# A change to a kernel

A Trainium2 kernel in raw Bass. Each change is traced through the code before it is run; then its result is given, and at the end why.

## The inputs

From the reference program:

~~~python
D_MODEL = 1024
BATCH = 1
SEQ = 1024
DEPTH = 1
N_MEM = 256
GDN_HEADS = 4
GDN_HEAD_DIM = 128
GDN_CONV = 4
GDN_CHUNK = 64
SWA_HEADS = 8
SWA_HEAD_DIM = 64
DILATED_BRANCHES = ((128, 1), (512, 4), (2048, 16))
SWA_BLOCK = 128
MEM_HEADS = 4
MEM_HEAD_DIM = D_MODEL // MEM_HEADS
D_FF = 2816
EPS = 1e-6
GDN_W = GDN_HEADS * GDN_HEAD_DIM
SWA_W = SWA_HEADS * SWA_HEAD_DIM
MIX_W = GDN_W + SWA_W
IN_SIZES = (GDN_W, GDN_W, GDN_W, GDN_W, GDN_HEADS, GDN_HEADS, SWA_W, SWA_W, SWA_W)
IN_COLS = sum(IN_SIZES)
IN_SPLITS = tuple(int(c) for c in np.cumsum(IN_SIZES)[:-1])
kernel_name = "hybrid_gdn_dilated_alibi_macaron_sandwich"
_drawn_inputs = setup_inputs
def setup_inputs(seed: int = 0) -> dict:
    key = jax.random.key(seed)
    ks = iter(jax.random.split(key, 40))
    nrm = lambda shape, fan_in: jax.random.normal(next(ks), shape, jnp.float32) * (fan_in ** -0.5)
    gain = lambda n: 1.0 + 0.05 * jax.random.normal(next(ks), (DEPTH, n), jnp.float32)
    x = jax.random.normal(next(ks), (BATCH, SEQ, D_MODEL), jnp.float32)
    mem = jax.random.normal(next(ks), (BATCH, N_MEM, D_MODEL), jnp.float32)
    a_log = jnp.log(jax.random.uniform(next(ks), (DEPTH, GDN_HEADS), jnp.float32, 1.0, 16.0))
    dt = jnp.exp(jax.random.uniform(next(ks), (DEPTH, GDN_HEADS), jnp.float32,
                                    np.log(1e-3), np.log(1e-1)))
    dt_bias = dt + jnp.log(-jnp.expm1(-dt))
    return {
        "x": x,
        "mem": mem,
        "ffn1_pre_g": gain(D_MODEL),
        "ffn1_w_gate": nrm((DEPTH, D_MODEL, D_FF), D_MODEL),
        "ffn1_w_up": nrm((DEPTH, D_MODEL, D_FF), D_MODEL),
        "ffn1_w_down": nrm((DEPTH, D_FF, D_MODEL), D_FF),
        "ffn1_post_g": gain(D_MODEL),
        "mix_pre_g": gain(D_MODEL),
        "w_in": nrm((DEPTH, D_MODEL, IN_COLS), D_MODEL),
        "gdn_conv_w": nrm((DEPTH, GDN_CONV, 3 * GDN_W), GDN_CONV),
        "gdn_a_log": a_log,
        "gdn_dt_bias": dt_bias,
        "gdn_norm_g": gain(GDN_HEAD_DIM),
        "w_out": nrm((DEPTH, MIX_W, D_MODEL), MIX_W),
        "mix_post_g": gain(D_MODEL),
        "mem_pre_g": gain(D_MODEL),
        "mem_kv_g": gain(D_MODEL),
        "mem_wq": nrm((DEPTH, D_MODEL, D_MODEL), D_MODEL),
        "mem_wk": nrm((DEPTH, D_MODEL, D_MODEL), D_MODEL),
        "mem_wv": nrm((DEPTH, D_MODEL, D_MODEL), D_MODEL),
        "mem_wo": nrm((DEPTH, D_MODEL, D_MODEL), D_MODEL),
        "mem_post_g": gain(D_MODEL),
        "ffn2_pre_g": gain(D_MODEL),
        "ffn2_w_gate": nrm((DEPTH, D_MODEL, D_FF), D_MODEL),
        "ffn2_w_up": nrm((DEPTH, D_MODEL, D_FF), D_MODEL),
        "ffn2_w_down": nrm((DEPTH, D_FF, D_MODEL), D_FF),
        "ffn2_post_g": gain(D_MODEL),
    }
def setup_inputs(seed=0):
    import zlib
    import numpy as np
    out = dict(_drawn_inputs(seed))
    spreads = {}
    factors = {'ffn2_pre_g': 2.937, 'ffn2_post_g': 4.208}
    for name, (base, spread) in spreads.items():
        noise = np.random.default_rng([zlib.crc32(name.encode()), seed]).standard_normal(out[name].shape)
        drawn = base * np.exp(spread * noise) if base else spread * noise
        out[name] = __import__('jax').numpy.asarray(drawn.astype(out[name].dtype))
    for name, factor in factors.items():
        out[name] = (out[name] * factor).astype(out[name].dtype)
    return out
~~~

## The kernel

This version passes the check below. Parts that the changes do not touch are left out, as marked.

~~~python
from contextlib import ExitStack
import math
import concourse.bass as bass
from concourse import mybir
F32 = mybir.dt.float32
F32R = mybir.dt.float32r
I32 = mybir.dt.int32
ACT = mybir.ActivationFunctionType
ALU = mybir.AluOpType
AXX = mybir.AxisListType.X
P = 128
D = 1024
S = 1024
NMEM = 256
KT = D // P
TOK = 512
HALVES = S // TOK
TT = TOK // P
CH = (6, 6, 6, 4)
F0 = (0, 6, 12, 18)
EPS = 1e-6
GH, GD = 4, 128
AH, AD = 8, 64
# ... lines 24 to 32 left out
NBANK = 4
# ... lines 34 to 61 left out
EV = []
EVC = []
TURNS = {}
# ... lines 65 to 68 left out
        for kind, n, tiles, engines in parts:
# ... lines 70 to 92 left out
PRE_TILES = (2, 4, 4, 4, 4, 4, 4, 4, 4)
# ... lines 94 to 105 left out
BIAS_TICKS = 8
# ... lines 107 to 120 stand in the diff
            t.append(("pair", u // 8 - 1, 0))
        if h and u >= 12 and u % 8 == 4:
            t += [("merge", (u - 12) // 8, k) for k in range(4)]
    if h:
        t += [("idle", 0, 0)] * 4 + [("merge", 3, k) for k in range(4)]
# ... lines 126 to 130 left out
def hybrid_layer(nc, t):
    ctx = ExitStack()
    with ctx:
# ... lines 134 to 143 left out
        def sem(name):
            return ctx.enter_context(nc.semaphore(name))
        K = 1024
# ... lines 147 to 152 left out
        HA = WL + 12 * K
        HC = HA + 32 * K
        OT = HC + 32 * K
        CZ = OT + 16 * K
# ... lines 157 to 166 left out
        ha = (at("ha_hi", [P, KT, TOK], HA, F32R), at("ha_lo", [P, KT, TOK], HA + 16 * K, F32R))
# ... lines 168 to 174 left out
        oT = at("oT", [P, TT, D], OT)
        res_cz = at("res_cz", [P, TT, D], CZ)
        memx = at("memx", [P, TT, D], CZ)
# ... lines 178 to 189 left out
        junk_z = at("junk_z", [P, D], CZ + 20 * K)
# ... lines 191 to 207 left out
        ssq_post = small("ssq_post", [P, 32])
        rs_post = small("rs_post", [P, 32])
        ssq_end = small("ssq_end", [P, 8])
# ... lines 211 to 213 left out
        A = [ctx.enter_context(nc.psum_tensor(f"acc{b}", [P, 512], F32)) for b in range(NBANK)]
        SB = [ctx.enter_context(nc.psum_tensor(f"side{b}", [P, 512], F32)) for b in range(4)]
# ... lines 216 to 218 left out
        q_dram = scratch("q_dram", (HALVES, P, 4, TOK))
# ... lines 220 to 225 left out
        RES = (oT, oT, res_hc, oT, res_cz, res_cz, oT, res_cz)
        R_OF_Q = {3: 0, 4: 1, 5: 2, 6: 3, 7: 4, 8: 5}
        HALF_OF_R = (0, 1, 0, 0, 1, 1, 0, 1)
        XN = (memx, xbuf, xbuf, oT, oT, oT, oT, res_cz, res_cz)
        OPER = (ha, hb, ha, hb, ha, hc, ha, hb, hb)
# ... lines 231 to 237 stand in the diff
            nt = PRE_TILES[q] if q is not None else TT
# ... lines 239 to 245 stand in the diff
        grow_in = sem("grow_in")
# ... lines 247 to 261 left out
        pre_tr = sem("pre_tr")
        pre_hi = sem("pre_hi")
        pre_lo = sem("pre_lo")
        post_ssq = sem("post_ssq")
        post_v = sem("post_v")
        post_rs = sem("post_rs")
        post_x = sem("post_x")
        end_ssq = sem("end_ssq")
        end_fg = sem("end_fg")
        end_sum = sem("end_sum")
# ... lines 272 to 282 left out
        delta = {n: sem("d_" + n) for n in (
            "ab_psum", "ab_sbuf", "ab_exp", "g_ready", "g_sums", "g_spread", "g_exp",
            "tok_major", "squares", "sumsq", "meansq", "roots", "k_decayed", "row_scale", "beta_v", "decay_exp",
            "decay", "decay_scaled", "kk_qk", "A_ready", "qk_decayed", "qk_masked", "T_first",
            "U_psum", "U_sbuf", "A_block", "AU_psum", "AU_sbuf", "UAU_psum", "T_psum", "T_level",
            "U_level", "kS_qS", "state_decayed", "R_ready", "out_decayed", "vnew_psum", "vnew_sbuf", "out_psum",
# ... lines 289 to 295 stand in the diff
            "scores", "neg_max", "probs", "probs_normed", "pT_psum", "pT_sbuf", "out_psum", "out_hi",
# ... lines 297 to 317 left out
        G_, KD, DECAY, A_, QK_, T_, U_, AU, R_, VNEW = 0, 2, 4, 5, 6, 9, 10, 11, 14, 15
# ... lines 319 to 325 left out
        qbT = cT[:, 0:4, :]
# ... lines 327 to 362 left out
        def _(sp):
            g = [0]
            def load(view, src):
# ... lines 366 to 391 left out
            def kv_in():
                cols(t["w_in"], QB0 + 6 * P, 2)
# ... lines 394 to 400 stand in the diff
                sp.dma_start(xbuf[:, k, :], t["x"][0][k * P:(k + 1) * P, :]).then_inc(x_first[k], 16)
            for j in range(2, KT):
                load(cview, wcols(t["mem_wk"], j * P))
# ... lines 404 to 440 left out
        def _(pool):
            job = [None]
            def tick(n=1):
                for _ in range(n):
                    if job[0] is not None:
                        next(job[0], None)
# ... lines 447 to 484 left out
            def roots(ssq, rs, n, own, done):
                pool.tensor_scalar(rs[:, n:n + 1], ssq[:, n:n + 1], 1.0 / D, EPS, ALU.mult, ALU.add).then_inc(own, 1)
                pool.wait_ge(own, n + 1)
                pool.tensor_tensor(rs[:, n:n + 1], rs[:, n:n + 1], half_pow[:, 0:1], ALU.pow).then_inc(done, 1)
            def norm(r, q):
                nt = PRE_TILES[q] if q is not None else TT
                off = 2 if r is not None else 0
                for s in range(norm_ticks(r, q)):
                    if r is not None:
                        if s == 0:
                            pool.dma_start(GROW[r][:], t[POST_GAIN[r]][0].partition_broadcast(P)).then_inc(grow_in, 16)
                        if s < nt:
                            pool.wait_ge(post_ssq, r * TT + s + 1)
                            roots(ssq_post, rs_post, r * TT + s, post_v, post_rs)
                        if 1 <= s <= nt:
                            k = s - 1
                            pool.wait_ge(post_x, r * TT + k + 1)
                            dst = x_dram if r < 6 else t["out"][0]
                            hrow = (HALF_OF_R[r] * TT + k) * P
                            pool.dma_start(dst[hrow:hrow + P, :], xbuf[:, k, :]).then_inc(x_stored[k], 16)
                    if q is not None and off <= s < nt + off:
                        n = PRE_BASE[q] + s - off
                        pool.wait_ge(pre_ssq, n + 1)
# ... lines 508 to 514 stand in the diff
                if r is not None:
                    for k in range(TT):
                        pool.wait_ge(x_stored[k], 16 * (r + 1))
                else:
                    pool.wait_ge(pre_tr, (q + 1) * KT)
                x_load(src, h)
            def bias_job():
                pool.wait_ge(pre_tr, KT)
                pool.iota(lc[:, 0, 0:TOK].bitcast(I32), pattern=[[-1, TOK]], base=TOK - P, channel_multiplier=1).then_inc(attn["distance"], 1)
                pool.iota(lc[:, 0, TOK:BW].bitcast(I32), pattern=[[-4, LB]], base=TOK, channel_multiplier=4).then_inc(attn["distance"], 1)
                for _ in range(BIAS_TICKS):
                    yield
            def biases():
                pool.wait_ge(attn["log_count"], TT)
# ... lines 529 to 591 left out
            def mixer(h):
# ... lines 593 to 599 left out
                for what, l, k in MIXER[h]:
                    n = h * TT + l
                    if what == "chunk":
# ... lines 603 to 618 left out
                        elif k == 3:
                            pool.wait_ge(delta["kS_qS"], n + 1)
                            pool.tensor_tensor(state[:], state[:], bc_h(sm[:, 5, cs]), ALU.mult).then_inc(delta["state_decayed"], 1)
                            pool.wait_ge(delta["qk_decayed"], n + 1)
# ... lines 623 to 630 left out
                    elif what == "load" and l == 0:
                        pool.wait_ge(delta["gated"], (h + 1) * TT)
                        if h == 0:
# ... lines 634 to 642 stand in the diff
                        u = l
# ... lines 644 to 651 left out
                    yield
# ... lines 653 to 662 stand in the diff
            keep(pool.affine_select(out=ident[:], in_=ident[:], compare_op=ALU.not_equal, fill=1.0,
# ... lines 664 to 696 left out
            mix_job = mixer(1)
# ... lines 698 to 703 left out
            for n in range(6):
                if n:
                    qkv_store(1, n - 1)
                tick(2)
            qkv_store(1, 5)
            finish()
# ... lines 710 to 718 stand in the diff
                tick(2)
# ... lines 720 to 723 left out
            job[0] = mix_job
# ... lines 725 to 728 left out
            pool.wait_ge(pre_tr, 8 * KT)
# ... lines 730 to 738 left out
            pool.wait_ge(pre_tr, 9 * KT)
# ... lines 740 to 745 left out
            def end_store(k):
                pool.wait_ge(post_x, 7 * TT + k + 1)
# ... lines 748 to 757 stand in the diff
                    end_store(k - 1)
# ... lines 759 to 762 left out
        def _(pe):
# ... lines 764 to 766 left out
            def tick():
                if job[0] is not None:
                    next(job[0], None)
# ... lines 770 to 773 left out
                job[0] = None
# ... lines 775 to 784 stand in the diff
                    pe.wait_ge(acc_act if e == "a" else acc_dve, c)
            def emptied(n):
                pe.wait_ge(acc_act, EVC[n][0])
                pe.wait_ge(acc_dve, EVC[n][1])
            def cgran(op, sub, n=TOK, m=P):
# ... lines 790 to 795 left out
                out = A[BANK[i] % NBANK][0:m, 0:n]
                for k in range(KT):
                    pe.matmul(out, hi[:, k, 0:m], xh[:, k, 0:n], start=(k == 0), stop=False)
                    pe.matmul(out, hi[:, k, 0:m], xl[:, k, 0:n], start=False, stop=False)
                    done = pe.matmul(out, lo[:, k, 0:m], xh[:, k, 0:n], start=False, stop=(k == KT - 1))
                    if k == KT - 1:
# ... lines 802 to 810 stand in the diff
                    pe.wait_ge(w_lo_ok, i + 1)
                    if act0 is not None:
                        pe.wait_ge(act_lo_ok, act0 + 2 * j + 2)
                    for tt in range(tiles):
                        if j == 0:
                            bank_free(BANK[i] + tt)
                        out = A[(BANK[i] + tt) % NBANK][:]
                        ts = slice(tt * P, (tt + 1) * P)
                        for k in range(2):
                            kk = 2 * j + k
                            pe.matmul(out, xh[:, kk, ts], hi[:, k, :], start=(kk == 0), stop=False)
                            pe.matmul(out, xl[:, kk, ts], hi[:, k, :], start=False, stop=False)
                            done = pe.matmul(out, xh[:, kk, ts], lo[:, k, :], start=False, stop=(kk == 2 * n - 1))
                        if j == n - 1 or tt == tiles - 1:
                            done.then_inc(pe_done, 1)
                        if any(c and c[-1] == tt for c in CUTS[tiles, sub]):
                            tick()
                    if any(not c for c in CUTS[tiles, sub]):
                        tick()
# ... lines 830 to 849 left out
            def ready(q):
                pe.wait_ge(pre_lo, (q + 1) * KT)
            def norm(r, q):
                for _ in range(norm_ticks(r, q)):
                    yield
                if q is None:
                    return
                nt = PRE_TILES[q]
# ... lines 858 to 870 stand in the diff
                    yield
            def mixer(h):
                def tok(n, l, b):
                    for hd in range(GH):
                        tr = pe.transpose(SB[b][:, hd * P:(hd + 1) * P], chunk_of(l, b)[:, hd, :], ident[:])
                    tr.then_inc(delta["tok_major"], 1)
                def output_tr(n, l):
                    pe.wait_ge(delta["out_normed"], n + 1)
                    for hd in range(GH):
                        tr = pe.transpose(SB[3][:, hd * P:(hd + 1) * P], chunk_of(l, 2)[:, hd, :], ident[:])
                    tr.then_inc(delta["outT_psum"], 1)
                def chunk(l, k):
                    n = h * TT + l
                    v, s = (k - LEVEL0) // 2, 2 ** ((k - LEVEL0) // 2 + 1) if k >= LEVEL0 else 0
                    if k == 0:
                        if l:
                            pe.wait_ge(delta["out_sbuf"], n)
# ... lines 888 to 916 left out
                    elif k == 3:
                        pe.wait_ge(delta["T_first"], n + 1)
                        for hd in range(GH):
                            hs = slice(hd * P, (hd + 1) * P)
                            tr = pe.transpose(SB[0][:, hs], arena[:, T_, hs], ident[:])
                        tr.then_inc(delta["U_psum"], 1)
                    elif k < LEVEL0 + 12 and (k - LEVEL0) % 2 == 0:
# ... lines 924 to 938 left out
                        if v:
                            if v == 1:
                                pe.wait_ge(delta["out_decayed"], n + 1)
                            for hd in range(GH):
                                hs = slice(hd * P, (hd + 1) * P)
                                if s == P // 2:
                                    c0 = slice(hd * P, hd * P + s)
                                    tr = pe.transpose(SB[2][0:s, c0], arena[0:s, U_, c0], ident[0:s, 0:s])
# ... lines 947 to 955 stand in the diff
                            pe.wait_ge(delta["T_level"], 5 * n + v)
# ... lines 957 to 959 left out
                        for hd in range(GH):
# ... lines 961 to 964 left out
                            else:
# ... lines 966 to 971 stand in the diff
# ... lines 972 to 984 left out
                def qk(u):
                    hd, i = u // TT, u % TT
                    n = h * UNITS + u
# ... lines 988 to 994 stand in the diff
# ... lines 995 to 997 left out
                    if h == 0:
                        m = (i + 1) * P
                        mm = pe.matmul(out[:, 0:m], qbT[rows, p, i * P:(i + 1) * P], k_ring(p)[rows, 0, 0:m], start=True, stop=True)
# ... lines 1001 to 1006 left out
                    mm.then_inc(attn["scores"], 1)
                def p_transposed(u):
# ... lines 1009 to 1017 left out
                    for c in range(nk):
                        tr = pe.transpose(SB[2][:, c * P:(c + 1) * P], prob_of(n)[:, c * P:(c + 1) * P], ident[:])
                    tr.then_inc(attn["pT_psum"], 1)
                def pv(u):
# ... lines 1022 to 1024 left out
                    ch = slice((hd % 2) * AD, (hd % 2 + 1) * AD)
# ... lines 1026 to 1078 left out
            def memory(h):
                B = SB
# ... lines 1081 to 1123 left out
            def ffn(f, op, c0, c1, sub, sub_dn=2):
                for c in range(c0, c1):
                    up(op, CH[c], sub)
                    dn(c, sub_dn)
# ... lines 1128 to 1150 left out
            pe.wait_ge(mask_st, N_CONST)
# ... lines 1152 to 1158 stand in the diff
            for _ in range(2):
                rgroup(hb, 4, TT, 2)
# ... lines 1161 to 1163 left out
            gdn_in(ha, 2)
            finish()
            ready(5)
            mix_job = mixer(1)
# ... lines 1168 to 1171 left out
            qk_in(ha, 2)
            z_in(ha, 2)
            finish()
            pe.wait_ge(memo["out_lo"], 8)
# ... lines 1176 to 1189 stand in the diff
                rgroup(hb, 4, TT, 2)
            job[0] = norm(4, 7)
            up(ha, 4, 2)
            finish()
            ready(7)
            for _ in range(KT):
# ... lines 1196 to 1229 left out
        def _(act):
# ... lines 1231 to 1235 left out
            def tick():
                if job[0] is not None:
                    next(job[0], None)
# ... lines 1239 to 1242 left out
                job[0] = None
# ... lines 1244 to 1253 stand in the diff
                act.wait_ge(w_landed[j % RING], 16 * (j // RING + 1))
                if j >= RING:
                    act.wait_ge(pe_done, DONE[j - RING])
                if j in (START["gdn0"] + 12, START["gdn1"] + 12):
                    act.activation(cview(w_hi, j)[:, :, 0:8], cview(w_raw, j)[:, :, 0:8], ACT.Copy).then_inc(w_hi_ok, 1)
                else:
                    act.activation(w_hi[:, j % RING, :], w_raw[:, j % RING, :], ACT.Copy).then_inc(w_hi_ok, 1)
            def flush():
                first, second = pend
# ... lines 1263 to 1267 left out
            def section(sub, between=None):
                i = g[0]
                g[0] += 1
                first, second = pend
# ... lines 1272 to 1282 left out
            def copy_out(n, val, dst, cols=TOK):
                if EV[n][0] == "a":
                    act.wait_ge(pe_done, val)
                    act.activation(dst, A[n % NBANK][:, 0:cols], ACT.Copy).then_inc(acc_act, 1)
            def cplain(n, sub, dst_of, cols=TOK, before=None):
                subs = sub if isinstance(sub, tuple) else (sub,) * n
                for j in range(n):
                    i = section(subs[j])
                    def out(i=i, j=j):
                        if before and EV[BANK[i]][0] == "a":
# ... lines 1293 to 1300 stand in the diff
                    cut = CUTS[tiles, sub]
                    i = g[0]
                    def some(s, i=i, cut=cut):
                        for tt in cut[s]:
                            if before and EV[BANK[i] + tt][0] == "a":
                                before(tt)
                            copy_out(BANK[i] + tt, TILE0[i] + tt + 1, dst_of(tt))
                    section(sub, some)
                    pend[0] = lambda s=sub - 1, some=some: some(s)
# ... lines 1310 to 1331 left out
            def ffn(c0, c1, sub, res, sub_dn=2):
                for c in range(c0, c1):
                    up(0, CH[c], sub)
                    dn(c, sub_dn, res)
# ... lines 1336 to 1368 left out
            def norm(r, q):
                nt = PRE_TILES[q] if q is not None else TT
                off = 2 if r is not None else 0
                h = HALF_OF_R[r] if r is not None else None
                for s in range(norm_ticks(r, q)):
                    if r is not None and s < nt:
                        n = r * TT + s
                        turn = TURNS[POST_FROM[r]][s]
                        act.wait_ge(acc_act, EVC[turn][0])
                        act.wait_ge(acc_dve, EVC[turn][1])
                        if n:
                            act.wait_ge(post_ssq, n)
                        if q is not None and s > off:
                            act.wait_ge(pre_ssq, PRE_BASE[q] + s - off)
                        act.activation(JUNK_POST[r][:], RES[r][:, s, :], ACT.Square,
                                       accum_out=ssq_post[:, n:n + 1]).then_inc(post_ssq, 1)
                    if q is not None and off <= s < nt + off:
# ... lines 1386 to 1393 stand in the diff
                            act.wait_ge(x_in[k], 16 * x_turn(r, q))
                        else:
                            act.wait_ge(post_x, r * TT + k + 1)
                        if n:
                            act.wait_ge(pre_ssq, n)
                        if r is not None:
                            act.wait_ge(post_ssq, r * TT + min(s + 1, nt))
                        src = memx if q == 0 else xbuf
                        act.activation(JUNK_PRE[q][:], src[:, k, :], ACT.Square,
                                       accum_out=ssq_pre[:, n:n + 1]).then_inc(pre_ssq, 1)
                    yield
                if q is None:
                    return
# ... lines 1407 to 1415 stand in the diff
                    yield
            def mixer(h):
                def chunk(l, k):
                    n = h * TT + l
                    v, s = (k - LEVEL0) // 2, 2 ** ((k - LEVEL0) // 2 + 1) if k >= LEVEL0 else 0
                    if k == 0:
                        act.wait_ge(delta["tok_major"], 4 * n + 1)
                        act.activation(arena[:, DECAY, :], SB[0][:], ACT.Square).then_inc(delta["squares"], 1)
                        act.wait_ge(delta["tok_major"], 4 * n + 2)
                        act.activation(arena[:, A_, :], SB[1][:], ACT.Square).then_inc(delta["squares"], 1)
                        if l:
                            act.wait_ge(delta["out_sbuf"], n)
                            act.activation(chunk_of(l - 1, 1), chunk_of(l - 1, 0), ACT.Square).then_inc(delta["out_squares"], 1)
# ... lines 1429 to 1432 left out
                    elif k == 3:
                        act.wait_ge(delta["U_psum"], n + 1)
                        act.activation(arena[:, U_, :], SB[0][:], ACT.Copy).then_inc(delta["U_sbuf"], 1)
# ... lines 1436 to 1504 left out
            def memory(h):
                B = SB
# ... lines 1507 to 1533 left out
            first = norm(None, 0)
# ... lines 1535 to 1561 left out
            flush()
# ... lines 1563 to 1569 stand in the diff
            rows_to(res_hc, 4, 2)
# ... lines 1571 to 1576 left out
            mix_job = mixer(1)
# ... lines 1578 to 1583 left out
            finish()
# ... lines 1585 to 1597 stand in the diff
            job[0] = norm(4, 7)
            up(0, 4, 2)
            finish()
            cplain(KT, 2, lambda j: qm[1][:, j, :])
# ... lines 1602 to 1621 left out
            for ch in range(2):
                for k in range(TT):
                    act.wait_ge(acc_dve, EV[turn0 + (ch - 1) * TT + k][1])
# ... lines 1625 to 1631 stand in the diff
        def _(dve):
# ... lines 1633 to 1642 left out
            def tick():
                if job[0] is not None:
                    next(job[0], None)
# ... lines 1646 to 1649 left out
                job[0] = None
# ... lines 1651 to 1660 stand in the diff
                dve.wait_ge(w_hi_ok, j + 1)
                if j in (START["gdn0"] + 12, START["gdn1"] + 12):
                    dve.tensor_tensor(cview(w_lo, j)[:, :, 0:8], cview(w_raw, j)[:, :, 0:8],
                                      cview(w_hi, j)[:, :, 0:8].bitcast(F32), ALU.subtract).then_inc(w_lo_ok, 1)
                else:
                    dve.tensor_tensor(w_lo[:, j % RING, :], w_raw[:, j % RING, :], w_hi[:, j % RING, :].bitcast(F32),
                                      ALU.subtract).then_inc(w_lo_ok, 1)
            def flush():
                first, second = pend
# ... lines 1670 to 1674 left out
            def section(sub, between=None):
                i = g[0]
                g[0] += 1
                first, second = pend
# ... lines 1679 to 1689 left out
            def copy_out(n, val, dst, cols=TOK):
                if EV[n][0] == "d":
                    dve.wait_ge(pe_done, val)
                    dve.tensor_copy(dst, A[n % NBANK][:, 0:cols]).then_inc(acc_dve, 1)
            def cplain(n, sub, dst_of, cols=TOK, before=None):
                subs = sub if isinstance(sub, tuple) else (sub,) * n
                for j in range(n):
                    i = section(subs[j])
                    def out(i=i, j=j):
                        if before and EV[BANK[i]][0] == "d":
# ... lines 1700 to 1707 stand in the diff
                    cut = CUTS[tiles, sub]
                    i = g[0]
                    def some(s, i=i, cut=cut):
                        for tt in cut[s]:
                            put(tt, BANK[i] + tt, TILE0[i] + tt + 1)
                    section(sub, some)
                    pend[0] = lambda s=sub - 1, some=some: some(s)
# ... lines 1715 to 1735 left out
            def dn(c, sub, res, halves=(0, 1)):
                for ch in halves:
                    def put(tt, turn, val, ch=ch):
# ... lines 1739 to 1748 left out
            def ffn(c0, c1, sub, res, sub_dn=2):
                for c in range(c0, c1):
                    up(0, CH[c], sub)
                    dn(c, sub_dn, res)
# ... lines 1753 to 1783 left out
            def kv_in(h, sub):
                cplain(2, sub, lambda j: qkv_slot(h, 6 + j), before=lambda j: slot_free(dve, h, 6 + j))
                def put(tt, turn, val):
# ... lines 1787 to 1790 left out
            def norm(r, q):
                nt = PRE_TILES[q] if q is not None else TT
                off = 2 if r is not None else 0
                for s in range(norm_ticks(r, q)):
                    if r is not None and 1 <= s <= nt:
                        k = s - 1
                        n = r * TT + k
                        f = RES[r][:, k, :]
                        if k == 0:
                            dve.wait_ge(grow_in, 16 * (r + 1))
                        dve.wait_ge(x_in[k], 16 * x_turn(r, q))
                        dve.wait_ge(post_rs, n + 1)
                        link(dve.scalar_tensor_tensor(out=f, in0=f, scalar=rs_post[:, n:n + 1], in1=GROW[r][:],
                                                      op0=ALU.mult, op1=ALU.mult))
                        dve.scalar_tensor_tensor(out=xbuf[:, k, :], in0=f, scalar=POST_C[r], in1=xbuf[:, k, :],
                                                 op0=ALU.mult, op1=ALU.add).then_inc(post_x, 1)
                    if q is not None and off < s <= nt + off:
                        k = s - off - 1
                        n = PRE_BASE[q] + k
                        dve.wait_ge(pre_rs, n + 1)
                        if r is not None:
                            dve.wait_ge(post_x, r * TT + k + 1)
                        src = memx if q == 0 else xbuf
                        dve.tensor_scalar(XN[q][:, k, :], src[:, k, :], rs_pre[:, n:n + 1], None, ALU.mult).then_inc(pre_xn, 1)
                    yield
                if q is None:
                    return
# ... lines 1818 to 1828 stand in the diff
                di, ti = dd.bitcast(I32), lm.bitcast(I32)
                dve.wait_ge(attn["distance"], 2)
# ... lines 1831 to 1853 left out
            def mixer(h):
# ... lines 1855 to 1857 left out
                ab = flat(sm[:, 16:18, :]).rearrange("p (l e) -> p l e", e=8)
# ... lines 1859 to 1878 left out
                def chunk(l, k):
# ... lines 1880 to 1906 left out
                    elif k == 2:
# ... lines 1908 to 1913 left out
                        dve.tensor_tensor(hv(QK_), sv(3), hv(DECAY), ALU.mult).then_inc(delta["qk_decayed"], 1)
# ... lines 1915 to 1931 left out
                    elif k < LEVEL0 + 12:
                        dve.wait_ge(delta["UAU_psum"], 6 * n + v + 1)
# ... lines 1934 to 1940 stand in the diff
                        dve.wait_ge(delta["state_decayed"], n + 1)
                        dve.wait_ge(delta["out_decayed"], n + 1)
                        dve.tensor_tensor(state[:], state[:], sv(0), ALU.add).then_inc(delta["state_ready"], 1)
                        dve.tensor_tensor(chunk_of(l, 0), chunk_of(l, 0), sv(2), ALU.add).then_inc(delta["out_sbuf"], 1)
                def smax(u):
# ... lines 1946 to 1950 left out
                    dve.wait_ge(attn["scores"], n + 1)
# ... lines 1952 to 1965 left out
                def fin(u):
                    n = h * UNITS + u
                    hd, i = u // TT, u % TT
                    ch = slice((hd % 2) * AD, (hd % 2 + 1) * AD)
# ... lines 1970 to 1972 left out
                        dve.tensor_copy(onat_of(hd // 2)[:, :, i, ch], both_parts).then_inc(attn["out_sbuf"], 1)
# ... lines 1974 to 2057 left out
            def memory(h):
                B = SB
# ... lines 2060 to 2087 left out
            first = norm(None, 0)
# ... lines 2089 to 2098 stand in the diff
            rows_to(vm_made, 4, 2, 2)
# ... lines 2100 to 2115 left out
            flush()
# ... lines 2117 to 2123 stand in the diff
            rows_to(res_hc, 4, 2)
# ... lines 2125 to 2130 left out
            mix_job = mixer(1)
# ... lines 2132 to 2137 left out
            finish()
# ... lines 2139 to 2151 stand in the diff
            job[0] = norm(4, 7)
            up(0, 4, 2)
            finish()
            cplain(KT, 2, lambda j: qm[1][:, j, :])
# ... lines 2156 to 2219 left out
~~~

## The check

Each version is built for the chip and then run in the instruction-level simulator with its race detector on. The run must end, and the outputs must be finite and agree with the reference within bounds. A version can fail by a data race, a semaphore race, a deadlock, NaN or inf, wrong values, a read of memory that it has not written, or a refusal by the build. The simulator fills memory that was never written with NaN and refuses most reads of bytes that still belong to an earlier tile.

## Change 1, to the kernel above

~~~diff
--- before.py
+++ after.py
@@ -107,14 +107,14 @@
 MEMO_TICKS = 19
 CHUNK_TICKS = 18
 LEVEL0 = 4
-Q0_SUB = (2, 2, 2, 3, 3, 3, 3, 3)
-SLACK = {2: 10, 3: 4, 4: 4, 5: 10, 6: 5, 7: 4, 8: 10}
-O0_SUB = 3
+Q0_SUB = (2, 2, 3, 3, 3, 3, 3, 3)
+SLACK = {2: 10, 3: 4, 4: 4, 5: 10, 7: 4, 8: 10}
+O0_SUB = (2, 2, 2, 3)
 def mixer_ticks(h):
-    t = [("ab", k, 0) for k in range(3)]
+    t = [("ab", 0, 0), ("ab", 1, 0), ("idle", 0, 0), ("ab", 2, 0)]
     t += [("chunk", l, k) for l in range(TT) for k in range(CHUNK_TICKS)]
     t += [("last", k, 0) for k in range(3)]
-    t += [("load", k, 0) for k in range(4)]
+    t += [("load", k, 0) for k in range(6 + h)]
     for u in range(-2, UNITS + 1):
         t.append(("att", u, 0))
         if h == 0 and u % 8 == 0 and u > 0:
@@ -231,7 +231,7 @@
         GROW = (grow_z, grow_z, grow_a, grow_c, grow_z, grow_z, grow_z, grow_z)
         JUNK_POST = (junk_z, junk_z, junk_a, junk_c, junk_z, junk_z, junk_z, junk_z)
         JUNK_PRE = (junk_z, junk_z, junk_z, junk_z, junk_z, junk_a, junk_c, junk_z, junk_z)
-        PRE_BANKS = [A if q == 6 else SB for q in range(9)]
+        PRE_BANKS = [SB + A] + [SB] * 8
         def x_turn(r, q):
             return r + 2 if r is not None else q - 1
         def norm_ticks(r, q):
@@ -239,7 +239,7 @@
             return nt + (3 if r is not None and q is not None else 1) + SLACK.get(q, 0)
         gain_in = [sem("gain_in_mem"), sem("gain_in_ffn1")]
         const_in = sem("const_in")
-        mem_in = sem("mem_in")
+        mem_in = [sem(f"mem_in{k}") for k in range(2)]
         x_first = [sem(f"x_first{k}") for k in range(TT)]
         x_in = [sem(f"x_in{k}") for k in range(TT)]
         x_stored = [sem(f"x_stored{k}") for k in range(TT)]
@@ -289,7 +289,7 @@
             "state_ready", "out_sbuf", "out_squares", "out_meansq", "out_roots",
             "out_normed", "outT_psum", "gated", "mix_hi", "mix_lo")}
         attn = {n: sem("a_" + n) for n in (
-            "distance", "log_count", "q_in", "kv_in0", "kv_in1", "bias_in0", "bias_in1", "scores", "max",
+            "distance", "log_count", "q_in0", "q_in1", "kv_in0", "kv_in1", "bias_in0", "bias_in1", "scores", "max",
             "neg_max", "probs", "pT_psum", "pT_sbuf", "out_psum", "out_sbuf", "outT_psum", "outT_sbuf",
             "stat_out", "stat_in", "merge_diff", "merge_exp", "out_merged", "outT_sum")}
         memo = {n: sem("m_" + n) for n in (
@@ -394,7 +394,7 @@
                 for j in range(4):
                     load(rview, wrows(t["w_in"], 2 * j * P, VB0))
             for k in range(2):
-                sp.dma_start(memx[:, k, :], t["mem"][0][k * P:(k + 1) * P, :]).then_inc(mem_in, 16)
+                sp.dma_start(memx[:, k, :], t["mem"][0][k * P:(k + 1) * P, :]).then_inc(mem_in[k], 16)
             load(cview, wcols(t["mem_wk"], 0))
             load(cview, wcols(t["mem_wk"], P))
             for k in range(TT):
@@ -508,7 +508,7 @@
                         roots(ssq_pre, rs_pre, n, pre_v, pre_rs)
                     yield
                 if q is not None:
-                    for k in range(KT // 2):
+                    for k in range(KT // 2 + (q == 6)):
                         yield
             def x_next(src, h, r, q):
                 pool.wait_ge(pre_xn, PRE_BASE[q] + PRE_TILES[q])
@@ -634,9 +634,10 @@
                             for k2 in range(2):
                                 pool.wait_ge(bias_stored[k2], 16 * AH // 2)
                         staged(pool, h)
-                        pool.dma_start(qbT, q_dram[h]).then_inc(attn["q_in"], 16)
                         kv_load(h, 0)
+                        pool.dma_start(qbT[:, 0, :], q_dram[h][:, 0, :]).then_inc(attn["q_in0"], 16)
                         bias_load(h, 0)
+                        pool.dma_start(qbT[:, 1:4, :], q_dram[h][:, 1:4, :]).then_inc(attn["q_in1"], 16)
                         kv_load(h, 1)
                         bias_load(h, 1)
                     elif what == "att":
@@ -653,10 +654,6 @@
             def chain(*jobs):
                 for j in jobs:
                     yield from j
-            def both(first, second):
-                for _ in first:
-                    next(second, None)
-                    yield
             keep(pool.memset(half_pow[:], -0.5))
             keep(pool.memset(ones[:], 1.0))
             keep(pool.memset(ident[:], 0.0))
@@ -710,9 +707,9 @@
             pool.wait_ge(memo["out_lo"], 8)
             x_load(x_dram, 0)
             job[0] = mix_job
-            tick(O0_SUB * 8)
+            tick(2 * sum(O0_SUB))
             pool.wait_ge(pe_done, DONE[START["kv1"] - 1])
-            job[0] = both(norm(3, 6), mix_job)
+            job[0] = norm(3, 6)
             for n in range(6):
                 if n in (1, 2):
                     qkv_store(1, 5 + n)
@@ -748,10 +745,13 @@
                 pool.dma_start(t["out"][0][(TT + k) * P:(TT + k + 1) * P, :], xbuf[:, k, :]).then_inc(x_stored[k], 16)
             for k in range(TT):
                 n = 7 * TT + k
+                pool.wait_ge(end_ssq, k + 1)
+                pool.tensor_scalar(ssq_post[:, n:n + 1], ssq_end[:, k:k + 1], 1.0, 4.0 * EPS, ALU.mult, ALU.add).then_inc(end_sum, 1)
+            for k in range(TT):
+                n = 7 * TT + k
                 pool.wait_ge(end_ssq, TT + k + 1)
-                pool.tensor_tensor(ssq_post[:, n:n + 1], ssq_end[:, k:k + 1], ssq_end[:, TT + k:TT + k + 1], ALU.add).then_inc(end_sum, 1)
-                pool.wait_ge(end_sum, k + 1)
-                pool.tensor_scalar(rs_post[:, n:n + 1], ssq_post[:, n:n + 1], 4.0 / D, 4.0 * EPS, ALU.mult, ALU.add).then_inc(post_v, 1)
+                pool.wait_ge(end_sum, TT)
+                pool.tensor_tensor(rs_post[:, n:n + 1], ssq_end[:, TT + k:TT + k + 1], ssq_post[:, n:n + 1], ALU.add).then_inc(post_v, 1)
                 pool.wait_ge(post_v, n + 1)
                 pool.tensor_tensor(rs_post[:, n:n + 1], rs_post[:, n:n + 1], half_pow[:, 0:1], ALU.pow).then_inc(post_rs, 1)
                 if k:
@@ -775,10 +775,6 @@
             def chain(*jobs):
                 for j in jobs:
                     yield from j
-            def both(first, second):
-                for _ in first:
-                    next(second, None)
-                    yield
             def bank_free(n):
                 if n >= NBANK:
                     e, c = EV[n - NBANK]
@@ -802,9 +798,10 @@
                         done.then_inc(pe_done, 1)
                     if k in KCUT[sub]:
                         tick()
-            def rgroup(op, n, tiles, sub, act0=None):
+            def rgroup(op, n, tiles, subs, act0=None):
                 xh, xl = op
                 for j in range(n):
+                    sub = subs[j] if isinstance(subs, tuple) else subs
                     i = g[0]
                     g[0] += 1
                     hi, lo = rview(w_hi, i), rview(w_lo, i)
@@ -858,13 +855,17 @@
                 for k in range(KT):
                     if k == 0:
                         pe.wait_ge(pre_xn, PRE_BASE[q] + nt)
-                    elif k >= 4:
+                        if q == 6:
+                            pe.wait_ge(delta["out_sbuf"], TT + 2)
+                    elif k >= len(PRE_BANKS[q]):
                         pe.wait_ge(pre_lo, q * KT + k - 3)
                     for tt in range(nt):
-                        tr = pe.transpose(PRE_BANKS[q][k % 4][:, tt * P:(tt + 1) * P],
+                        tr = pe.transpose(PRE_BANKS[q][k % len(PRE_BANKS[q])][:, tt * P:(tt + 1) * P],
                                           XN[q][:, tt, k * P:(k + 1) * P], ident[:])
                     tr.then_inc(pre_tr, 1)
                     if k % 2:
+                        yield
+                    if (q, k) == (6, 5):
                         yield
             def bias_job():
                 for _ in range(BIAS_TICKS):
@@ -947,9 +948,6 @@
                                 else:
                                     tr = pe.transpose(SB[2][:, hs], arena[:, U_, hs], ident[:])
                             tr.then_inc(delta["T_psum"], 1)
-                        elif l:
-                            pe.wait_ge(delta["qk_decayed"], n + 1)
-                            output_tr(n - 1, l - 1)
                     elif k < LEVEL0 + 12:
                         m = 6 * n + v
                         if v:
@@ -966,6 +964,9 @@
                                 mm = pe.matmul(pairs_of(SB[1][:, hs], s, 1), arena[:, T_, hs],
                                                pairs_of(arena[:, AU, hs], s, 1), start=True, stop=True)
                         mm.then_inc(delta["UAU_psum"], 1)
+                        if v == 0 and l:
+                            pe.wait_ge(delta["qk_decayed"], n + 1)
+                            output_tr(n - 1, l - 1)
                     elif k == LEVEL0 + 12:
                         pe.wait_ge(delta["U_level"], 6 * n + 6)
                         for hd in range(GH):
@@ -988,7 +989,9 @@
                     p = hd // 2
                     rows = slice(64 * (hd % 2), 64 * (hd % 2) + 64)
                     if u == 0:
-                        pe.wait_ge(attn["q_in"], 16 * (h + 1))
+                        pe.wait_ge(attn["q_in0"], 16 * (h + 1))
+                    if u == 8:
+                        pe.wait_ge(attn["q_in1"], 16 * (h + 1))
                     if u % 8 == 0:
                         s = attn["kv_in0"] if p % 2 == 0 else attn["kv_in1"]
                         pe.wait_ge(s, 64 * h + (96 if h else 32) * (p // 2 + 1))
@@ -1152,7 +1155,8 @@
             job[0] = mixer(0)
             up(ha, 2, 3)
             dn(0, 3)
-            ffn(0, ha, 1, 4, 2)
+            ffn(0, ha, 1, 3, 2)
+            ffn(0, ha, 3, 4, 3, 3)
             finish()
             pe.wait_ge(delta["mix_lo"], 2)
             job[0] = norm(1, 4)
@@ -1176,14 +1180,12 @@
             job[0] = mix_job
             for _ in range(2):
                 rgroup(hc, 4, TT, O0_SUB)
-            job[0] = both(norm(3, 6), mix_job)
+            job[0] = norm(3, 6)
             kv_in(ha, 2)
-            emptied(TURNS["kv1"][-1])
             finish()
             ready(6)
             job[0] = mix_job
-            ffn(1, ha, 0, 1, 3, 2)
-            ffn(1, ha, 1, 2, 2, 2)
+            ffn(1, ha, 0, 2, 3, 3)
             finish()
             pe.wait_ge(delta["mix_lo"], 4)
             for _ in range(2):
@@ -1244,10 +1246,6 @@
             def chain(*jobs):
                 for j in jobs:
                     yield from j
-            def both(first, second):
-                for _ in first:
-                    next(second, None)
-                    yield
             def split(j):
                 if j >= NG:
                     return
@@ -1293,8 +1291,9 @@
                             before(j)
                         copy_out(BANK[i], DONE[i], dst_of(j), cols)
                     pend[0] = out
-            def rgroup(n, tiles, sub, dst_of, before=None):
+            def rgroup(n, tiles, subs, dst_of, before=None):
                 for j in range(n):
+                    sub = subs[j] if isinstance(subs, tuple) else subs
                     if j < n - 1:
                         section(sub)
                         continue
@@ -1386,8 +1385,7 @@
                         k = s - off
                         n = PRE_BASE[q] + k
                         if q == 0:
-                            if k == 0:
-                                act.wait_ge(mem_in, 16 * nt)
+                            act.wait_ge(mem_in[k], 16)
                         elif q == 1:
                             act.wait_ge(x_first[k], 16)
                         elif r is None:
@@ -1407,9 +1405,11 @@
                 w = nt * P
                 for k in range(KT):
                     act.wait_ge(pre_tr, q * KT + k + 1)
-                    act.activation(OPER[q][0][:, k, 0:w], PRE_BANKS[q][k % 4][:, 0:w], ACT.Copy,
+                    act.activation(OPER[q][0][:, k, 0:w], PRE_BANKS[q][k % len(PRE_BANKS[q])][:, 0:w], ACT.Copy,
                                    scale=g_pre[:, PRE_GAIN[q], k:k + 1]).then_inc(pre_hi, 1)
                     if k % 2:
+                        yield
+                    if (q, k) == (6, 5):
                         yield
             def bias_job():
                 for _ in range(BIAS_TICKS):
@@ -1563,7 +1563,8 @@
             up(4, 6, 3)
             staged(act, 0)
             dn(0, 3, oT)
-            ffn(1, 4, 2, oT)
+            ffn(1, 3, 2, oT)
+            ffn(3, 4, 3, oT, 3)
             finish()
             job[0] = norm(1, 4)
             flush()
@@ -1585,13 +1586,12 @@
             job[0] = mix_job
             rows_to(oT, 4, O0_SUB)
             flush()
-            job[0] = both(norm(3, 6), mix_job)
+            job[0] = norm(3, 6)
             kv_in(1, 2)
             flush()
             finish()
             job[0] = mix_job
-            ffn(0, 1, 3, oT, 2)
-            ffn(1, 2, 2, oT, 2)
+            ffn(0, 2, 3, oT, 3)
             finish()
             rows_to(res_cz, 4, 2)
             flush()
@@ -1625,7 +1625,7 @@
                     act.wait_ge(post_ssq, 7 * TT)
                     if ch or k:
                         act.wait_ge(end_ssq, ch * TT + k)
-                    act.activation(junk_z[:, 0:TOK], res_cz[:, k, ch * TOK:(ch + 1) * TOK], ACT.Square,
+                    act.activation(junk_z[:, 0:TOK], res_cz[:, k, ch * TOK:(ch + 1) * TOK], ACT.Square, scale=(4.0 / D) ** 0.5,
                                    accum_out=ssq_end[:, ch * TT + k:ch * TT + k + 1]).then_inc(end_ssq, 1)
             assert g[0] == NG
         @block.vector
@@ -1651,10 +1651,6 @@
             def chain(*jobs):
                 for j in jobs:
                     yield from j
-            def both(first, second):
-                for _ in first:
-                    next(second, None)
-                    yield
             def split(j):
                 if j >= NG:
                     return
@@ -1700,8 +1696,9 @@
                             before(j)
                         copy_out(BANK[i], DONE[i], dst_of(j), cols)
                     pend[0] = out
-            def rgroup(n, tiles, sub, put):
+            def rgroup(n, tiles, subs, put):
                 for j in range(n):
+                    sub = subs[j] if isinstance(subs, tuple) else subs
                     if j < n - 1:
                         section(sub)
                         continue
@@ -1818,11 +1815,13 @@
                 w = nt * P
                 for k in range(KT):
                     dve.wait_ge(pre_hi, q * KT + k + 1)
-                    dve.scalar_tensor_tensor(out=OPER[q][1][:, k, 0:w], in0=PRE_BANKS[q][k % 4][:, 0:w],
+                    dve.scalar_tensor_tensor(out=OPER[q][1][:, k, 0:w], in0=PRE_BANKS[q][k % len(PRE_BANKS[q])][:, 0:w],
                                              scalar=g_pre[:, PRE_GAIN[q], k:k + 1],
                                              in1=OPER[q][0][:, k, 0:w].bitcast(F32),
                                              op0=ALU.mult, op1=ALU.subtract).then_inc(pre_lo, 1)
                     if k % 2:
+                        yield
+                    if (q, k) == (6, 5):
                         yield
             def bias_job():
                 dd, m4, m16, lm = (lc[:, i, :] for i in range(4))
@@ -1934,7 +1933,7 @@
                         np_ = P if s < P // 2 else s
                         u_s = pairs_of(arena[0:np_, U_, :], s, 1)
                         dve.tensor_tensor(u_s, u_s, pairs_of(SB[1][0:np_, :], s, 1), ALU.subtract).then_inc(delta["U_level"], 1)
-                        if v == 0 and l:
+                        if v == 1 and l:
                             out_gate(n - 1, l - 1)
                     elif k == LEVEL0 + 13:
                         dve.wait_ge(delta["out_psum"], n + 1)
@@ -2089,10 +2088,10 @@
             for _ in range(norm_ticks(None, 0)):
                 next(first, None)
             split(0)
-            split(1)
             dve.wait_ge(gain_in[0], 16)
             for _ in first:
                 pass
+            split(1)
             dve.wait_ge(gain_in[1], 16)
             job[0] = norm(None, 1)
             cplain(KT, 2, lambda j: km_made[:, j, :], NMEM)
@@ -2117,7 +2116,8 @@
             up(4, 6, 3)
             staged(dve, 0)
             dn(0, 3, oT)
-            ffn(1, 4, 2, oT)
+            ffn(1, 3, 2, oT)
+            ffn(3, 4, 3, oT, 3)
             finish()
             job[0] = norm(1, 4)
             flush()
@@ -2139,13 +2139,12 @@
             job[0] = mix_job
             rows_to(oT, 4, O0_SUB)
             flush()
-            job[0] = both(norm(3, 6), mix_job)
+            job[0] = norm(3, 6)
             kv_in(1, 2)
             flush()
             finish()
             job[0] = mix_job
-            ffn(0, 1, 3, oT, 2)
-            ffn(1, 2, 2, oT, 2)
+            ffn(0, 2, 3, oT, 3)
             finish()
             rows_to(res_cz, 4, 2)
             flush()
~~~

### Trace

1. Hunks, in order.
- Constants: `Q0_SUB` sums to 22 (was 21). `SLACK` loses key 6. `O0_SUB` becomes a tuple of sum 9 (was 3 × 4 = 12). The mixer gets an idle tick among "ab", and 6 + h "load" ticks.
- `PRE_BANKS`: q = 0 uses eight banks (SB then A), q = 6 moves from A to SB.
- Semaphores: `mem_in` becomes a pair; `q_in` splits into `q_in0`, `q_in1`.
- sp: one semaphore per memory row tile.
- Pool: extra yield for q = 6, reordered and split q load, `both` removed, 18 ticks in O0, final statistics rearranged.
- PE: tuple `subs`, bank waits by `len(PRE_BANKS[q])`, `out_sbuf` wait at q = 6, `output_tr` moved one tick later, q waits, ffn cuts, `emptied` removed.
- ACT and DVE mirror these; ACT scales the final squares; DVE moves `out_gate` to v = 1 and `split(1)` after `first`.

2. Tuple `subs`. PE, ACT and DVE each set `sub = subs[j] if isinstance(subs, tuple) else subs` before `CUTS[tiles, sub]` and `section(sub)`. Values are 2, 2, 2, 3, and the passing code already uses both with four tiles. Two O0 groups give 18 ticks, and Pool's `tick(2 * sum(O0_SUB))` gives 18. `rows_to` is left out, so its forwarding of the tuple is not visible.

3. Memory rows. ACT at k = 0, 1 does `act.wait_ge(mem_in[k], 16)` before its Square. DVE reads `memx[:, k, :]` after `pre_rs`, which Pool raises after `pre_ssq` n + 1, so the landed row is ordered through ACT. Each semaphore carries one DMA, and 16 is its full count.

4. q = 0 banks. k = 0..3 go to SB, k = 4..7 to A[0..3], and `elif k >= len(PRE_BANKS[q])` never holds. Is A[0] rewritten by the first memory-K matmul while ACT or DVE still reads k = 4? The first four turns have no `bank_free` wait. `ready(q)` waits `pre_lo >= (q + 1) * KT`, that is 8 for q = 0, and each `pre_lo` follows its `pre_hi`. The call lies in left-out lines, but those matmuls need all of `ha`, which the same count guards. For q = 1, SB is free by the same count, and k = 4 waits `pre_lo >= 9`, the reader of bank 0.

5. DVE `split(1)` now follows `first`. The q = 0 transposes need `pre_xn` and `ident`, not `w_lo`. ACT's high part does not wait on DVE's low part of the same weight. No cycle forms, only a delay.

6. Tick counts of mixer(1). "ab" takes 4 ticks, each chunk 18. The two chunks end at 40 = 22 + 18. The 18 is O0; the 22 equals the new `Q0_SUB` sum, as the old 21 equalled 3 + 18. The lines that attach that job are left out, but the numbers agree. So the mixer is suspended with chunk l = 1 complete and chunk 2 not begun.

7. q = 6 in SB. PE waits `delta["out_sbuf"]` ≥ TT + 2 = 6, which DVE raises at n = 5, chunk l = 1. That instruction reads `sv(2)`, follows the `sv(0)` read, and DVE has waited `out_decayed` 6. The chunk's last SB readers are therefore past. Can the wait hang? DVE reaches it before its norm(3, 6), because the chunk's last tick is within the 40. After q = 6, `ready(6)` precedes the resumed mixer, so SB is empty again.

8. `OPER[6]` is `ha`, and `kv_in(ha, 2)` reads `ha`. Formerly the norm had 4 + 3 + 5 = 12 ticks, all of kv_in's, and the transposes came after `emptied`. Now norm has 7 idle ticks, and the transposes run inside kv_in. Does ACT overwrite operands still being read?
- kv_in has 2 column groups (ticks 1–4), then four row groups j = 0..3 on ticks 5–6, 7–8, 9–10, 11–12. Row group j reads `kk = 2 * j + k`, slices 2j and 2j + 1 only.
- Tick 8, the end of j = 1: transposes k = 0, 1, read last by j = 0.
- Tick 9, inside j = 2: k = 2, 3, read last by j = 1.
- Tick 10: k = 4, 5. The second tick of j = 2 falls after the last tile, either by `c[-1] == tt` for the last cut or by the tick after the loop, so slices 4, 5 have been read.
- Tick 11: the extra `(q, k) == (6, 5)` yield does nothing.
- Tick 12, the end of j = 3: k = 6, 7, already read.

ACT writes slice k only after `pre_tr >= q * KT + k + 1`. The TensorE page of the Trainium skill says matmuls start and complete in program order, so that increment covers the earlier reads. DVE's low write follows `pre_hi`. The overlap is closed by the added yield, and removing `emptied` loses nothing, since A is not used there.

9. Do the engines stall on each other there? ACT squares q = 6 at s = 2..5, DVE writes XN at s = 3..6, and all of it is issued by tick 7. PE asks for `pre_xn` at tick 8. Pool gives roots at s up to 5 and has the same 7 + 5 ticks. DVE's `some` copies between ticks 11 and 12 wait on tiles PE issues before its tick 12. No cycle appears.

10. Output transpose one tick later. PE issues the UAU matmuls of v = 0, then waits `qk_decayed` and `out_normed`, and writes SB[3]. DVE does `U_level` v = 0, then `out_gate` at v = 1 after `U_level` v = 1. PE needs nothing from `out_gate` to issue v = 1's T, AU and UAU work as printed, in SB[2], SB[0..1]. The step at LEVEL0 + 12 waits `U_level` 6n + 6, after the gate in DVE order. The last chunk uses the "last" ticks, unchanged.

11. q load. `q_dram[h][:, 0, :]` and `qbT[:, 0, :]` are both [128, 512]; the rest is [128, 3, 512]. Units u < 8 have p = hd // 2 = 0, and u = 8 is the first with p = 1. The waits 16(h + 1) match one DMA per half on each semaphore. kv and bias loads keep their counts.

12. ffn cuts. First block: PE `ffn(0, ha, 1, 3, 2)` and `ffn(0, ha, 3, 4, 3, 3)` match ACT and DVE `ffn(1, 3, 2, oT)`, `ffn(3, 4, 3, oT, 3)`. Second block: `ffn(1, ha, 0, 2, 3, 3)` matches `ffn(0, 2, 3, oT, 3)`. Chunks covered are unchanged. Every printed use of `both` is gone too.

13. Final statistics. Scale is (4/1024)^0.5 = 0.0625, so each half sum is 4/D times the squares. `ssq_post` = first + 4·EPS, then the second half is added: the old value. Pool waits `end_ssq` k + 1, then TT + k + 1, matching ACT's order, and `end_sum` reaches TT = 4 before the second loop. `post_v` still rises once per n. Other readers of `end_sum` are not printed.

14. Weighing. No printed line leads to a failure. The riskiest access is ACT's write of `ha` for q = 6 under kv_in's reads, closed by the `(6, 5)` yield and the `pre_tr` wait; next is SB at q = 6, closed by the `out_sbuf` wait. Remaining doubt sits in left-out tick lines. The forecast is a pass.

Verdict before the run: it passes the check (chance of passing: 87 in 100).

### Result

The version passed the check. It also gave the right result on a Trainium2 chip.

## Why change 1 passed

A near version failed with a data race:

~~~text
RaceCondition: Single-core race (core 0)
WRITE(ha_hi_58) without proper synchronization with prior op READ(ha_hi_58) which is PE instruction #6639, but this WRITE is only synchronized with PE instructions through #6632.
Prior Instruction I-9555 :  PE Matmult out=[dt.float32@acc0_set:[[512, 128], [1, 512]]] in=[dt.float32r@w_lo_57_set+1024:[[3072, 128], [1, 512]], dt.float32r@ha_hi_58_set+3328:[[4096, 128], [1, 128]]] start_tensor_calc=False stop_tensor_calc=False tile_size=(128, 128) tile_position=(0, 0) 
[cut]
~~~

From that version to this one:

~~~diff
--- before.py
+++ after.py
@@ -109,5 +109,5 @@
 LEVEL0 = 4
 Q0_SUB = (2, 2, 3, 3, 3, 3, 3, 3)
-SLACK = {2: 10, 3: 4, 4: 4, 5: 10, 6: 0, 7: 4, 8: 10}
+SLACK = {2: 10, 3: 4, 4: 4, 5: 10, 7: 4, 8: 10}
 O0_SUB = (2, 2, 2, 3)
 def mixer_ticks(h):
@@ -509,5 +509,5 @@
                     yield
                 if q is not None:
-                    for k in range(KT // 2):
+                    for k in range(KT // 2 + (q == 6)):
                         yield
             def x_next(src, h, r, q):
@@ -865,4 +865,6 @@
                     tr.then_inc(pre_tr, 1)
                     if k % 2:
+                        yield
+                    if (q, k) == (6, 5):
                         yield
             def bias_job():
@@ -1408,4 +1410,6 @@
                     if k % 2:
                         yield
+                    if (q, k) == (6, 5):
+                        yield
             def bias_job():
                 for _ in range(BIAS_TICKS):
@@ -1817,4 +1821,6 @@
                                              op0=ALU.mult, op1=ALU.subtract).then_inc(pre_lo, 1)
                     if k % 2:
+                        yield
+                    if (q, k) == (6, 5):
                         yield
             def bias_job():
~~~

The tight place is `ha`. `kv_in(ha, 2)` still reads it as operand while norm(3, 6) refills it as `OPER[6]`. Row group j reads slices 2j and 2j + 1, and ACT may write slice k once `pre_tr` reaches 48 + k + 1. On PE matmuls start and complete in program order (TensorE page), so that count covers only matmuls issued before the transpose.

`SLACK` gives q = 6 nothing, so seven ticks pass and the transposes start on tick 8. Without the extra yield, k = 6 and 7 go out on tick 11, between the tiles of j = 3. With `if (q, k) == (6, 5): yield`, tick 11 does nothing and they go out on tick 12, after the last tile.

The near version's message fits. Offset 3328 is 6 × 512 + 256: slice 6, tile tt = 2, with `w_lo`, the third matmul of its k. From #6632 to #6639 are seven instructions, which fits four transposes of k = 7 and then three matmuls, if waits are not counted. The write is synchronized only through #6632, likely the last transpose of k = 6. The writer is cut off in the message; it is likely ACT's copy of slice 6. The matching yields on ACT and DVE, and the added Pool tick, keep all four generators in step. The rule is from the code plus the program-order statement of the TensorE page.

The trace in hindsight. The forecast was right. Step 8 decided it: it counted 4 column ticks and 8 row ticks, placed k = 6 and 7 on tick 12, and named the `(6, 5)` yield as what keeps them there. The near run confirms that exact slice. Steps 2, 4, 6, 8 and 13 rested partly on left-out lines: the body of `rows_to`, the place of `ready(0)`, where the mixer job is attached, `CUTS` with PE's `kv_in`, and other readers of `end_sum`. The pass settles those doubts for the simulator, and the stated chip run gave the right result.

To carry over. When a job that refills an operand buffer is moved inside the matmuls that still read it, count ticks to find where each transpose falls in PE's order, and check that the last reader of each slice is issued before the transpose whose increment releases that slice's overwrite.
